# A change to a kernel

A Trainium2 kernel in raw Bass. Each change is traced through the code before it is run; then its result is given, and at the end why.

## The inputs

From the reference program:

~~~python
D_MODEL = 1024
BATCH = 1
SEQ = 512
DEPTH = 2
GRID_W = 64
CTX_LEN = 256
N_MIXERS = 3
N_MOD = 9
D_FF = 2816
EPS = 1e-6
N_FOURIER_GROUPS = 4
D_CONV = D_MODEL
CONV_K = 31
N_HEADS = 16
HEAD_DIM = D_MODEL // N_HEADS
WIN_R = 8
WIN_C = 16
Q_BLOCK_C = 16
K_BAND_C = 32
N_COL_BLOCKS = GRID_W // Q_BLOCK_C
NEG_INF = -1e30
N_LAYERS_A = len(range(0, DEPTH, N_MIXERS))
N_LAYERS_B = len(range(1, DEPTH, N_MIXERS))
N_LAYERS_C = len(range(2, DEPTH, N_MIXERS))
kernel_name = "hybrid_fnet_conformer_natten_prefix_dit"
_drawn_inputs = setup_inputs
def setup_inputs(seed: int = 0) -> dict:
    key = jax.random.key(seed)
    ks = jax.random.split(key, 24)
    D = D_MODEL
    def nrm(k, shape, s):
        return jax.random.normal(k, shape, jnp.float32) * s
    return {
        "x": nrm(ks[0], (BATCH, SEQ, D), 1.0),
        "c": nrm(ks[1], (BATCH, D), 1.0),
        "ctx": nrm(ks[2], (BATCH, CTX_LEN, D), 1.0),
        "c_ctx": nrm(ks[3], (D,), 1.0),
        "w_mod": nrm(ks[4], (DEPTH, D, N_MOD * D), 0.5 * D ** -0.5),
        "b_mod": nrm(ks[5], (DEPTH, N_MOD * D), 0.02),
        "w_ff_in": nrm(ks[6], (DEPTH, 2, D, 2 * D_FF), D ** -0.5),
        "w_ff_out": nrm(ks[7], (DEPTH, 2, D_FF, D), D_FF ** -0.5),
        "fnet_w_out": nrm(ks[8], (N_LAYERS_A, D, D), D ** -0.5),
        "fnet_b_out": nrm(ks[9], (N_LAYERS_A, D), 0.02),
        "conv_w_in": nrm(ks[10], (N_LAYERS_B, D, 2 * D_CONV), D ** -0.5),
        "conv_b_in": nrm(ks[11], (N_LAYERS_B, 2 * D_CONV), 0.02),
        "conv_w_dw": nrm(ks[12], (N_LAYERS_B, CONV_K, D_CONV), CONV_K ** -0.5),
        "conv_b_dw": nrm(ks[13], (N_LAYERS_B, D_CONV), 0.02),
        "conv_ln_g": 1.0 + nrm(ks[14], (N_LAYERS_B, D_CONV), 0.02),
        "conv_ln_b": nrm(ks[15], (N_LAYERS_B, D_CONV), 0.02),
        "conv_w_out": nrm(ks[16], (N_LAYERS_B, D_CONV, D), D_CONV ** -0.5),
        "conv_b_out": nrm(ks[17], (N_LAYERS_B, D), 0.02),
        "na_w_qkv": nrm(ks[18], (N_LAYERS_C, D, 3 * D), D ** -0.5),
        "na_q_gain": 1.0 + nrm(ks[19], (N_LAYERS_C, HEAD_DIM), 0.02),
        "na_k_gain": 1.0 + nrm(ks[20], (N_LAYERS_C, HEAD_DIM), 0.02),
        "na_rpb": nrm(ks[21], (N_LAYERS_C, N_HEADS, 2 * WIN_R - 1, 2 * WIN_C - 1), 0.1),
        "na_w_o": nrm(ks[22], (N_LAYERS_C, D, D), D ** -0.5),
    }
def setup_inputs(seed=0):
    import zlib
    import numpy as np
    out = dict(_drawn_inputs(seed))
    spreads = {}
    factors = {'fnet_b_out': 8.0,
     'conv_b_in': 8.0,
     'conv_b_dw': 8.0,
     'conv_ln_g': 8.0,
     'conv_ln_b': 8.0,
     'conv_b_out': 8.0}
    for name, (base, spread) in spreads.items():
        noise = np.random.default_rng([zlib.crc32(name.encode()), seed]).standard_normal(out[name].shape)
        drawn = base * np.exp(spread * noise) if base else spread * noise
        out[name] = __import__('jax').numpy.asarray(drawn.astype(out[name].dtype))
    for name, factor in factors.items():
        out[name] = (out[name] * factor).astype(out[name].dtype)
    return out
~~~

## The kernel

This version passes the check below. Parts that the changes do not touch are left out, as marked.

~~~python
from contextlib import ExitStack
import numpy as np
import concourse.bass as bass
from concourse import mybir
F32 = mybir.dt.float32
F32R = mybir.dt.float32r
ALU = mybir.AluOpType
ACT = mybir.ActivationFunctionType
P = 128
EPS = 1e-6
N_GROUPS = 4
def hybrid_backbone(nc, x, c, w_mod, b_mod, w_ff_in, w_ff_out, fnet_w_out, fnet_b_out, conv_w_in,
                    conv_b_in, conv_w_dw, conv_b_dw, conv_ln_g, conv_ln_b, conv_w_out, conv_b_out,
                    dft_pair, dft_tail, out):
    T = x.shape[1]
    D = x.shape[2]
    KD = D // P
    TC = T // P
    FF = w_ff_out.shape[2]
    NI = FF // (2 * P)
    TAPS = conv_w_dw.shape[1]
# ... lines 22 to 28 left out
    HEAD = 4
    ROWS = 2 * NMU
    HEAD_ROW = ROWS - HEAD
    FF_UNIT0 = [HEAD, HEAD + NI + 1, HEAD + 2 * (NI + 1), None]
# ... lines 33 to 42 left out
    def before(ch, taps, less=0):
        return sum(len(t) - less for t in taps[:ch])
    TERMS = 4
    FFA, FNET, FFB, FFC, CONV, FFD = range(6)
    FF_PHASE = [FFA, FFB, FFC, FFD]
# ... lines 48 to 51 left out
    UP, DOWN, DOWN_LAST, FIRST = {}, {}, {}, {}
    WO_UNITS = {}
    x_, y_, z_ = 0, 1, 2
    FIRST[FFA] = [place(x_), place(y_)]
    for ph, f in ((FFA, 0), (FNET, None), (FFB, 1), (FFC, 2), (CONV, None), (FFD, 3)):
# ... lines 57 to 65 left out
        elif ph == FNET:
            TABLE_TAIL = place(z_)
# ... lines 68 to 70 left out
        else:
            CONV_UNITS = FIRST[ph] + [place((x_, y_, z_)[ch % 3]) for ch in range(2, KD)]
            WO_UNITS[ph] = [place(z_), place(x_), place(y_), place(z_)]
            FIRST[nxt] = [place(x_), place(y_)]
    PAIR = {FFA: 0, FNET: NI, FFB: NI + 3, FFC: 2 * NI + 3, CONV: 3 * NI + 3, FFD: 3 * NI + 9}
    TAIL = {FFA: 0, FNET: NI, FFB: NI + 1, FFC: 2 * NI + 1, FFD: 3 * NI + 1}
    HB = {"x": 0, FFA: KD}
    PROJ = [(o, None) for o in range(KD - 2)] + [(o, hf) for hf in range(2) for o in (KD - 2, KD - 1)]
    for prev, nxt, updates in ((FFA, FNET, KD * (NI + 1)), (FNET, FFB, len(PROJ)), (FFB, FFC, KD * (NI + 1)),
                               (FFC, CONV, KD * (NI + 1)), (CONV, FFD, len(PROJ))):
        HB[nxt] = HB[prev] + updates
    HN = [1, 2, 3, 4, 6]
    NORM_MOD = [4, 4, 6, 6, 7]
    NORM_FF = {1: 0, 3: 1, 4: 2}
    NORM_PROJ = {2: FNET, 6: CONV}
    HALF_ADDS = KD - 2
    HT = T // 2
    HALF = [slice(0, HT), slice(HT, T)]
    def last_round_h(f):
        return HB[FF_PHASE[f]] + KD * (NI - 1)
    def h_ready(n, hf, o):
        if n in NORM_FF:
            return last_round_h(NORM_FF[n]) + KD * hf + o + 1
        first = HB[NORM_PROJ[n]]
        return first + o + 1 if o < KD - 2 else first + KD - 2 + 2 * hf + (o - KD + 2) + 1
# ... lines 96 to 101 stand in the diff
    IN_ORDER = list(range(KD))
    OUT_ORDER = [(2 * hf + t, half) for hf in range(2) for half in range(2) for t in range(2)]
    OUT_BY_ACT = [0, 1, 2, 3, 5, 7]
    ctx = ExitStack()
    with ctx:
# ... lines 107 to 112 left out
        a_lo = sb("a_lo", [P, KD, T], F32R)
        p_hi = sb("p_hi", [P, 2, 2, T], F32R)
        p_lo = sb("p_lo", [P, 2, 2, T], F32R)
        w_hi = [sb(f"w_hi{b}", [P, 16, P], F32R) for b in range(3)]
        w_lo = [sb(f"w_lo{b}", [P, 16, P], F32R) for b in range(3)]
        raw_pair = [sb(f"raw_pair{s}", [P, 16, 2, P]) for s in range(2)]
# ... lines 119 to 164 left out
        ps = [ctx.enter_context(nc.psum_tensor(f"bank{b}", [P, 512], F32)) for b in range(8)]
        TOK_BANK, RSTD_BANK, MEAN_BANK, MOD_BANK, Y_SUM_BANK = 4, 5, 6, 7, 7
        HEAD_BANK = {2: 2, 3: 3}
# ... lines 168 to 174 left out
        SEQ_BANKS = [(4, 6)] * (N_GROUPS - 1) + [(1, 2)]
# ... lines 176 to 188 left out
        s_take = sem("chunk_for_h_ready")
        s_h = sem("h_chunk_updated")
        s_w_hi = [sem(f"w_hi_ready{b}") for b in range(3)]
        s_w = [sem(f"w_ready{b}") for b in range(3)]
# ... lines 193 to 198 left out
        s_mod_row = sem("mod_rows_updated")
        s_mod_t = sem("mod_transposed")
        s_mod = sem("mod_ready")
        s_gate = sem("gate_ready")
        s_gu = sem("gate_up_ready")
# ... lines 204 to 229 left out
        s_half_a = [sem(f"half_a_ready{hf}") for hf in range(2)]
# ... lines 231 to 263 left out
        def _(sp):
            def load_pair(pair, cols0, cols1):
                dst = raw_pair[pair % 2][:].rearrange("p (s k) j n -> p s k (j n)", s=2)
                sp.dma_start(dst[:, 0], cols0).then_inc(s_pair_in[pair % 2], 16)
                sp.dma_start(dst[:, 1], cols1).then_inc(s_pair_in[pair % 2], 16)
# ... lines 269 to 277 left out
            def fourier_pair(pair):
                sp.dma_start(raw_pair[pair % 2][:].rearrange("p a j n -> p (a j n)"),
                             dft_pair).then_inc(s_pair_in[pair % 2], 32)
# ... lines 281 to 286 left out
            def mod_loads(unit, layer, col):
                for half, src in enumerate(mod_unit(layer, col)):
                    sp.wait_ge(s_mod_mac, unit * 8 - 24 + 4 * (half + 1))
                    sp.dma_start(raw_mod[:, half], src).then_inc(s_mod_in[half], 16)
            for t in range(TC):
                sp.dma_start(x_rows[:, t], x[0, t * P:(t + 1) * P, :]).then_inc(s_x_in, 16)
            def head_load(unit):
                for half, src in enumerate(mod_unit(0, unit * MU)):
                    sp.dma_start(head_rows[unit][:, 4 * half:4 * half + 4], src).then_inc(
# ... lines 296 to 305 left out
            for half, src in enumerate(mod_unit(0, HEAD * MU)):
                sp.dma_start(raw_mod[:, half], src).then_inc(s_mod_in[half], 16)
            sp.wait_ge(s_mod_mac, 2 * KD)
            ff_pair(0, 1, 1)
            def converted(unit):
                sp.wait_ge(s_w[unit[0]], unit[1] + 1)
            def ff_step(f, i, unit, layer, col, load_up):
                if load_up is not None:
                    sp.wait_ge(s_w[UP[f][1][0]], i + (UP[f][1][1] + 1))
                    load_up()
                if not isinstance(i, int) or i > 0:
                    sp.wait_ge(s_w[DOWN[f][0]], i + DOWN[f][1])
# ... lines 318 to 324 left out
            def feed_forward(f, next_pairs):
                first = PAIR[FF_PHASE[f]]
                u0 = FF_UNIT0[f]
# ... lines 328 to 381 left out
            for n, (t, half) in enumerate(OUT_ORDER):
                sp.wait_ge(s_out_row, n + 1)
                sp.dma_start(out[0, t * P:(t + 1) * P, half * 512:(half + 1) * 512],
                             out_rows[0][:, t, half * 512:(half + 1) * 512]).then_inc(s_out, 16)
            sp.wait_ge(s_out, 16 * 2 * TC)
        @block.gpsimd
        def _(pool):
# ... lines 389 to 398 left out
            def square_add(n, hf, o):
                hs, r = HALF[hf], HN.index(n)
# ... lines 401 to 439 left out
        def _(act):
            def pair_hi(unit, pair, j):
                b = unit[0]
                act.wait_ge(s_pair_in[pair % 2], 32 * (pair // 2 + 1))
                act.activation(w_hi[b][:], raw_pair[pair % 2][:, :, j, :], ACT.Copy).then_inc(s_w_hi[b], 1)
            def down_hi(b, loads):
                act.wait_ge(s_down_in, loads)
                act.activation(w_hi[b][:], raw_down[:], ACT.Copy).then_inc(s_w_hi[b], 1)
# ... lines 448 to 482 left out
            def half_square(n, hf, o):
                hs, r = HALF[hf], HN.index(n)
# ... lines 485 to 488 left out
                act.activation(tmp_a[:, o % 2, hs], h[:, d, hs], ACT.Square).then_inc(s_half_sq[hf], 1)
# ... lines 490 to 493 left out
            def half_hi(n, hf, k, layer, v):
                hs = HALF[hf]
# ... lines 496 to 498 left out
            def ff_norm(n, layer, v, next_hi_unit, among=None):
                f = NORM_FF[n]
                act.activation(table_dummy[:], eps_col[:], ACT.Sqrt)
                act.wait_ge(s_take, last_round_h(f))
                next_hi_unit()
                for o in range(KD):
                    half_square(n, 0, o)
                for o in range(3):
                    half_square(n, 1, o)
                half_std(n, 0)
                half_square(n, 1, 3)
                for k in range(4):
                    half_hi(n, 0, k, layer, v)
                    half_square(n, 1, 4 + k)
                if among is None:
                    for k in range(4, KD):
                        half_hi(n, 0, k, layer, v)
                    half_std(n, 1)
                    for k in range(KD):
                        half_hi(n, 1, k, layer, v)
                    return
                act.wait_ge(s_half_rb[0], 1)
                act.activation(sq_sum[:, HALF[0]], rstd_bank(n, 0), ACT.Copy).then_inc(s_rstd_copy, 1)
                half_std(n, 1)
                for k in range(4):
                    half_hi(n, 1, k, layer, v)
                for hf in range(2):
                    for k in (4, 5):
                        half_hi(n, hf, k, layer, v)
                among()
                for hf in range(2):
                    for k in (6, 7):
                        half_hi(n, hf, k, layer, v)
# ... lines 532 to 553 left out
            def silu(f, i, ch):
                act.wait_ge(s_gu, i * 2 + (2 * NI * f + ch + 1))
                act.activation(tmp_a[:, ch], ps[2 * ch][:], ACT.Silu).then_inc(s_silu, 1)
            def product_hi(f, i, ch, par):
                act.wait_ge(s_prod, i * 2 + (2 * NI * f + ch + 1))
                act.activation(p_hi[:, par, ch], tmp_b[:, ch], ACT.Copy).then_inc(s_p_hi, 1)
            def next_hi(f, i, ch, par):
                pair = PAIR[FF_PHASE[f]] + par + 1
                act.wait_ge(s_pair_in[pair % 2], (i - par) * 16 + 32 * (pair // 2 + 1))
                b = UP[f][ch][0]
                act.activation(w_hi[b][:], raw_pair[pair % 2][:, :, ch, :], ACT.Copy).then_inc(s_w_hi[b], 1)
# ... lines 565 to 583 left out
            def feed_forward(f, next_unit):
                u0 = FF_UNIT0[f]
# ... lines 586 to 616 left out
            act.wait_ge(s_mod, 2)
# ... lines 618 to 638 left out
            act.wait_ge(s_take, HB[FNET] + 2)
            pair_hi(WO_UNITS[FNET][3], PAIR[FNET] + 2, 1)
            act.wait_ge(s_take, HB[FNET] + 4)
# ... lines 642 to 684 left out
            for j in range(3):
                pair_hi(units[j], PAIR[CONV] + 4 + j // 2, j % 2)
            squares(5, y_conv)
            modulated(5, ACT.Silu, vecs[:, LN_G:LN_G + KD], vecs[:, LN_B:LN_B + KD])
            act.wait_ge(s_take, HB[CONV] + 2)
            pair_hi(units[3], PAIR[CONV] + 5, 1)
            act.wait_ge(s_take, HB[CONV] + 4)
            pair_hi(FIRST[FFD][0], PAIR[FFD], 0)
            project_norm(6, 1, 6, lambda: pair_hi(FIRST[FFD][1], PAIR[FFD], 1))
            feed_forward(3, None)
            for n, (t, half) in enumerate(OUT_ORDER):
                if n in OUT_BY_ACT:
# ... lines 697 to 699 left out
                    act.activation(out_rows[0][:, t, half * 512:(half + 1) * 512],
                                   ps[n % 4][:], ACT.Copy).then_inc(s_out_row, 1)
        @block.vector
        def _(dve):
            def pair_lo(unit, pair, j):
                b, use = unit
# ... lines 706 to 711 stand in the diff
                dve.tensor_tensor(w_lo[b][:], raw_down[:], w_hi[b][:].bitcast(F32),
                                  ALU.subtract).then_inc(s_w[b], 1)
            def mod_mac(unit, half_ready, rows):
                for k in range(KD):
# ... lines 716 to 727 left out
            def mod_lo(unit):
                dve.wait_ge(s_mod_hi, unit + 1)
                dve.tensor_tensor(mod_acc_lo[:], mod_acc[:], mod_acc_hi[:].bitcast(F32),
                                  ALU.subtract).then_inc(s_mod_split, 1)
            def mod_half_ready(loads):
                def ready(half):
                    dve.wait_ge(s_mod_in[half], loads)
# ... lines 735 to 737 left out
            def mod_row(unit):
                dve.wait_ge(s_mod_sum, unit + 1)
                if not isinstance(unit, int) or unit > 0:
                    dve.wait_ge(s_mod_row, unit)
                dve.scalar_tensor_tensor(out=mod_rows[:], in0=ps[MOD_BANK][0:ROWS, :],
                                         scalar=ident[0:ROWS, bass.ds(unit, 1)], in1=mod_rows[:],
                                         op0=ALU.mult, op1=ALU.add).then_inc(s_mod_row, 1)
# ... lines 745 to 749 left out
            def row_range_columns(call, row0, row1, unit0):
# ... lines 751 to 754 left out
                dve.tensor_tensor(cols[0], src, cols[1], ALU.add).then_inc(s_mod, 1)
# ... lines 756 to 775 left out
            def normed(n, src, after=()):
                q = n // 5
                def lo(k):
                    dve.wait_ge(s_a_full, KD * q + k + 1)
                    dve.tensor_tensor(a_lo[:, k], tmp_c[:, k % 2], a_hi[:, k].bitcast(F32),
                                      ALU.subtract).then_inc(s_a, 1)
# ... lines 782 to 801 left out
            def half_normed(n, hf, k, layer, v):
                hs, r = HALF[hf], HN.index(n)
                if k == 0:
                    dve.wait_ge(s_half_rb[hf], r + 1)
                    dve.wait_ge(s_mod, NORM_MOD[r])
                copied = n == 1 and hf == 0 and k >= 4
                if copied:
                    dve.wait_ge(s_rstd_copy, 1)
                if k >= 4:
                    dve.wait_ge(s_half_a[hf], KD * r + k - 3)
                dve.scalar_tensor_tensor(out=half_tmp(k)[:, hs], in0=h[:, k, hs],
                                         scalar=mod[:, layer, (v + 1) * KD + k:(v + 1) * KD + k + 1],
                                         in1=sq_sum[:, hs] if copied else rstd_bank(n, hf), op0=ALU.mult, op1=ALU.mult).then_inc(s_half_t[hf], 1)
            def half_lo(n, hf, k, layer, v):
                hs = HALF[hf]
                dve.wait_ge(s_half_hi[hf], KD * HN.index(n) + k + 1)
                dve.scalar_tensor_tensor(out=a_lo[:, k, hs], in0=half_tmp(k)[:, hs],
                                         scalar=mod[:, layer, v * KD + k:v * KD + k + 1],
                                         in1=a_hi[:, k, hs].bitcast(F32), op0=ALU.add,
                                         op1=ALU.subtract).then_inc(s_half_a[hf], 1)
            def half_chunks(n, hf, ks, layer, v):
                for k in ks:
                    half_normed(n, hf, k, layer, v)
                    if k > ks[0]:
                        half_lo(n, hf, k - 1, layer, v)
# ... lines 827 to 836 stand in the diff
                    flush_half(f, 1, d)
                half_rstd(n, 0)
                flush_half(f, 1, 3)
# ... lines 840 to 857 stand in the diff
                half_chunks(n, 0, range(4, 6), layer, v)
                half_chunks(n, 1, range(4, 6), layer, v)
                among()
                half_chunks(n, 0, range(6, 8), layer, v)
                half_chunks(n, 1, range(6, 8), layer, v)
            def gated(f, i, ch, par):
                gate_product(f, i, ch)
                product_lo(f, i, ch, par)
# ... lines 866 to 868 left out
            def product_lo(f, i, ch, par):
                dve.wait_ge(s_p_hi, i * 2 + (2 * NI * f + ch + 1))
                dve.tensor_tensor(p_lo[:, par, ch], tmp_b[:, ch], p_hi[:, par, ch].bitcast(F32),
                                  ALU.subtract).then_inc(s_p, 1)
            def flush(f, done, d):
                dve.wait_ge(s_take, done * KD + (HB[FF_PHASE[f]] + d + 1))
                dve.scalar_tensor_tensor(out=h[:, d], in0=ps[4 + d % 4][:], scalar=half_gate[:, f, d:d + 1],
                                         in1=h[:, d], op0=ALU.mult, op1=ALU.add).then_inc(s_h, 1)
            def flush_half(f, hf, d):
                hs = HALF[hf]
                dve.wait_ge(s_take, last_round_h(f) + KD * hf + d + 1)
                dve.scalar_tensor_tensor(out=h[:, d, hs], in0=ps[4 + d % 4][:, hs], scalar=half_gate[:, f, d:d + 1],
                                         in1=h[:, d, hs], op0=ALU.mult, op1=ALU.add).then_inc(s_h, 1)
            def next_lo(f, i, ch, par):
                b, use = UP[f][ch]
# ... lines 884 to 891 stand in the diff
                    mod_lo(unit)
                gated(f, i, 0, par)
                if last_step:
                    down_lo(DOWN_LAST[f])
                else:
# ... lines 897 to 902 stand in the diff
                for d in range(KD):
                    flush(f, i - 1, d)
                if not last_step:
                    next_lo(f, i, 1, par)
                elif next_unit is not None:
                    pair_lo(next_unit[0], next_unit[1], 0)
            def feed_forward(f, next_unit):
                u0 = FF_UNIT0[f]
                if u0 is not None:
                    ring_mac(u0)
                gate_product(f, 0, 0)
                next_lo(f, 0, 0, 0)
                if u0 is not None:
                    mod_lo(u0 - 2)
                product_lo(f, 0, 0, 0)
                if u0 is not None:
                    mod_mac(u0 - 1, mod_half_ready(16 * (u0 + 2 - HEAD)), ring_rows)
                gated(f, 0, 1, 0)
                next_lo(f, 0, 1, 0)
                if u0 is not None:
# ... lines 923 to 930 stand in the diff
                    dve.wait_ge(s_mod, GATE_MOD[f])
                    dve.tensor_scalar(half_gate[:, f], mod[:, la, v * KD:(v + 1) * KD], 0.5, None,
                                      ALU.mult).then_inc(s_gate, 1)
                    dve.wait_ge(s_gate, f + 1)
                def step(i, par, with_unit, after_down=None):
                    ff_step(f, i, par, i + (u0 - 1) if with_unit else None, isinstance(i, int) and i == NI - 1,
                            next_unit, after_down)
# ... lines 938 to 943 left out
            def project(n, layer, v, after, first_lo_unit):
                ph = NORM_PROJ[n]
                def update(e):
                    o, hf = PROJ[e]
                    d, hs = WO_ORDER[o], slice(0, T) if hf is None else HALF[hf]
                    dve.wait_ge(s_take, HB[ph] + e + 1)
                    dve.scalar_tensor_tensor(out=h[:, d, hs], in0=ps[o % 4][:, hs],
                                             scalar=mod[:, layer, 5 * KD + d:5 * KD + d + 1], in1=h[:, d, hs],
# ... lines 952 to 957 left out
                update(6)
                first_lo_unit()
                update(7)
                update(8)
# ... lines 962 to 975 stand in the diff
                dve.tensor_tensor(mix_bias[:, layer], mod[:, layer, 5 * KD:6 * KD], vecs[:, col:col + KD],
                                  ALU.mult).then_inc(s_bias, 1)
                dve.wait_ge(s_bias, (KD + 1) * layer + 1)
                for d in range(KD):
# ... lines 980 to 988 left out
            def head_mac(unit):
                def ready(half):
                    dve.wait_ge(s_head_in[2 * unit + half], 16)
                mod_mac(unit, ready, lambda k: head_rows[unit][:, k])
            def head_row(unit):
                dve.wait_ge(s_head_sum, unit - 1)
                if unit == 2:
                    dve.wait_ge(s_mod_row, 1)
# ... lines 997 to 1012 left out
            mod_row(1)
# ... lines 1014 to 1024 left out
            pair_lo(FIRST[FFA][0], 0, 0)
            mod_columns(0)
            normed(0, h, [(4, lambda: pair_lo(FIRST[FFA][1], 0, 1))])
            feed_forward(0, (FIRST[FNET][0], PAIR[FNET]))
            def spectrum_lo(g):
# ... lines 1030 to 1036 stand in the diff
                if g + 1 < N_GROUPS:
                    spectrum_lo(g + 1)
                for cc in range(2):
                    dve.wait_ge(s_f_hi, 2 * g + cc + 1)
                    dve.tensor_tensor(a_lo[:, 2 * g + cc], ps[SEQ_BANKS[g][cc]][:], a_hi[:, 2 * g + cc].bitcast(F32),
                                      ALU.subtract).then_inc(s_f, 1)
                if g == N_GROUPS - 2:
                    pair_lo(WO_UNITS[FNET][0], PAIR[FNET] + 1, 0)
                if g == N_GROUPS - 1:
                    pair_lo(WO_UNITS[FNET][1], PAIR[FNET] + 1, 1)
                    pair_lo(WO_UNITS[FNET][2], PAIR[FNET] + 2, 0)
            project(2, 0, 6, [(2, lambda: pair_lo(WO_UNITS[FNET][3], PAIR[FNET] + 2, 1)),
# ... lines 1049 to 1057 stand in the diff
                    dve.wait_ge(s_sig, ch + 1)
                    if ch >= 3:
                        dve.wait_ge(s_term, before(ch - 2, POOL_TAPS))
                    dve.scalar_tensor_tensor(out=u_pad[:, ch % 3, HALO:HALO + T], in0=ps[2 * (ch % 2)][:],
                                             scalar=vecs[:, B_IN + ch:B_IN + ch + 1], in1=tmp_a[:, ch % 2],
                                             op0=ALU.add, op1=ALU.mult).then_inc(s_u, 1)
                    if ch + 2 < KD:
                        pair_lo(CONV_UNITS[ch + 2], PAIR[CONV] + (ch + 2) // 2, ch % 2)
                if ch == 0:
                    continue
# ... lines 1068 to 1073 left out
                for j, tap in enumerate(DVE_TAPS[c1]):
                    src, w = u_pad[:, c1 % 3, tap:tap + T], wdw[:, c1, tap:tap + 1]
                    if j == 0 and apart:
                        dve.tensor_scalar(even, src, w, None, ALU.mult).then_inc(s_tap, 1)
                        continue
# ... lines 1079 to 1106 left out
            for d in range(KD):
                dve.tensor_tensor(y_conv[:, d], y_conv[:, d], ps[MEAN_BANK][:],
                                  ALU.subtract).then_inc(s_center, 1)
# ... lines 1110 to 1129 left out
        def _(pe):
# ... lines 1131 to 1134 left out
            def mod_sum(unit):
                pe.wait_ge(s_mod_split, unit + 1)
                pe.matmul(ps[MOD_BANK][0:ROWS, :], ones_r[:], mod_acc_hi[:], start=True, stop=False,
                          skip_group_check=True)
                pe.matmul(ps[MOD_BANK][0:ROWS, :], ones_r[:], mod_acc_lo[:], start=False, stop=True,
                          skip_group_check=True).then_inc(s_mod_sum, 1)
            def mod_transpose(call):
                pe.wait_ge(s_mod_row, MOD_CALLS[call][1])
                bank = ps[MOD_T_BANK[call]]
                for j in range(UC):
                    ins = pe.transpose(bank[:, j * ROWS:(j + 1) * ROWS], mod_rows[:, j * P:(j + 1) * P],
                                       ident[0:ROWS, 0:ROWS])
                ins.then_inc(s_mod_t, 1)
            def head_sum(unit):
                for half in range(2):
                    pe.wait_ge(s_head_in[2 * unit + half], 16)
                    for k in range(4 * half, 4 * half + 4):
                        ins = pe.matmul(ps[HEAD_BANK[unit]][0:ROWS, :], silu_c[:, k:k + 1].to_broadcast([P, ROWS]),
                                        head_rows[unit][:, k], start=k == 0, stop=k == KD - 1)
                ins.then_inc(s_head_sum, 1)
            def token_sums(n):
                pe.wait_ge(s_sq_sum, ADDS * (n // 5 + 1))
                for t in range(TC):
                    ins = pe.matmul(ps[TOK_BANK][:, t:t + 1], sq_sum[:, t * P:(t + 1) * P], ones[:, 0:1],
                                    start=True, stop=True, skip_group_check=True)
                ins.then_inc(s_tok, 1)
            def spread_rstd(n):
                for t in range(TC):
                    pe.wait_ge(s_diag, TC * (n // 5) + t + 1)
                    ins = pe.matmul(ps[RSTD_BANK][:, t * P:(t + 1) * P], ones[:], diag[:, t], start=True,
                                    stop=True, skip_group_check=True)
                ins.then_inc(s_rb, 1)
            def half_sums(n, hf):
                r, bank = HN.index(n), tok_bank(n, hf)
                pe.wait_ge(s_half_add[hf], HALF_ADDS * (r + 1))
                pe.wait_ge(s_half_sq[hf], KD * (r + 1))
                for t in range(2):
                    tok = slice((2 * hf + t) * P, (2 * hf + t + 1) * P)
                    pe.matmul(bank[:, t:t + 1], sq_sum[:, tok], ones[:, 0:1], start=True, stop=False,
                              skip_group_check=True)
                    ins = pe.matmul(bank[:, t:t + 1], tmp_a[:, (KD - 1) % 2, tok], ones[:, 0:1], start=False,
                                    stop=True, skip_group_check=True)
                ins.then_inc(s_half_tok[hf], 1)
            def half_spread(n, hf):
                r, bank = HN.index(n), rstd_bank(n, hf)
                for t in range(2):
                    pe.wait_ge(s_half_diag[hf], 2 * r + t + 1)
                    ins = pe.matmul(bank[:, t * P:(t + 1) * P], ones[:], diag[:, 2 * hf + t], start=True, stop=True,
                                    skip_group_check=True)
# ... lines 1184 to 1189 stand in the diff
                    for s in range(2):
                        tile_hi, tile_lo = w_hi[b][:, s * KD + k], w_lo[b][:, s * KD + k]
                        pe.matmul(ps[banks + s][:, hs], tile_hi, a_hi[:, k, hs], start=k == 0, stop=False,
# ... lines 1193 to 1207 stand in the diff
                    for ch, (b, use) in enumerate(units):
                        if hf == 0:
                            pe.wait_ge(s_w[b], use + 1)
# ... lines 1211 to 1217 stand in the diff
                    for s in range(2):
                        tile_hi, tile_lo = w_hi[b][:, s * KD + k], w_lo[b][:, s * KD + k]
                        pe.matmul(ps[banks + s][:], tile_hi, a_hi[:, k], start=k == 0, stop=False,
                                  skip_group_check=True)
                        pe.matmul(ps[banks + s][:], tile_lo, a_hi[:, k], start=False, stop=False,
                                  skip_group_check=True)
                    if waits_a:
                        pe.wait_ge(s_a, k + 1)
# ... lines 1226 to 1239 stand in the diff
                for d in range(KD):
                    if d >= 4:
# ... lines 1242 to 1247 stand in the diff
                        ins = product(ps[4 + d % 4][:], w_hi[b][:, j * KD + d], w_lo[b][:, j * KD + d],
                                      p_hi[:, par, j], p_lo[:, par, j], j == 0, j == 1)
                    ins.then_inc(s_take, 1)
            def feed_forward(f, n):
                u0 = FF_UNIT0[f]
                if f == 0:
                    up(f, 0, 0, True)
# ... lines 1255 to 1271 stand in the diff
                        if late_unit:
                            pe.wait_ge(s_mod_row, u0)
# ... lines 1274 to 1280 stand in the diff
                        step(r * 2 + (2 + odd), odd, f < 3)
                for i in range(2 + 2 * LOOP_STEPS[f], NI):
                    step(i, i % 2, f < 3 and i <= UNIT_STEPS[f])
                b, use = DOWN_LAST[f]
                pe.wait_ge(s_w[b], use + 1)
                pe.wait_ge(s_p, 2 * NI * (f + 1))
            def last_down(f, hf, ds):
                hs, b = HALF[hf], DOWN_LAST[f][0]
                for d in ds:
                    pe.wait_ge(s_h, last_round_h(f) + KD * hf + d - 3)
                    for j in range(2):
                        ins = product(ps[4 + d % 4][:, hs], w_hi[b][:, j * KD + d], w_lo[b][:, j * KD + d],
                                      p_hi[:, 0, j, hs], p_lo[:, 0, j, hs], j == 0, j == 1)
                    ins.then_inc(s_take, 1)
            def last_round(f, n):
                last_down(f, 0, range(4))
                mod_transpose(2 if f == 0 else 3 + f)
                last_down(f, 0, range(4, KD))
                last_down(f, 1, range(4))
                half_sums(n, 0)
                last_down(f, 1, range(4, 6))
                half_spread(n, 0)
                last_down(f, 1, range(6, KD))
            def project(uses, order_waits, n):
                first = HB[NORM_PROJ[n]]
                for e, (o, hf) in enumerate(PROJ):
                    b, use = uses[o // 2]
                    hs, dd = slice(0, T) if hf is None else HALF[hf], o % 2
                    if dd == 0 and hf != 1:
                        pe.wait_ge(s_w[b], use + 1)
                    if o >= 4:
                        pe.wait_ge(s_h, first + (o - 3 if hf != 1 else e - 1))
                    for k in range(KD):
                        if o == 0:
                            pe.wait_ge(*order_waits(k))
                        ins = product(ps[o % 4][:, hs], w_hi[b][:, dd * KD + k], w_lo[b][:, dd * KD + k],
# ... lines 1317 to 1325 stand in the diff
                         ident[0:KD, 0:KD]).then_inc(s_c_t, 1)
            pe.wait_ge(s_x_in, 16 * TC)
            for d in range(KD):
                if d >= 4:
                    pe.wait_ge(s_h, d - 3)
                for t in range(TC):
                    ins = pe.transpose(ps[d % 4][:, t * P:(t + 1) * P], x_rows[:, t, d * P:(d + 1) * P], ident[:])
                ins.then_inc(s_take, 1)
# ... lines 1334 to 1336 left out
            mod_sum(0)
# ... lines 1338 to 1343 left out
            for k in range(KD):
                ins = pe.transpose(ps[6][:, 256 + 32 * k:256 + 32 * k + TAPS], wdw_rows[:, k],
                                   ident[0:TAPS, 0:TAPS])
            ins.then_inc(s_vec_t, 1)
            spread_rstd(0)
            head_sum(3)
            pe.wait_ge(s_mod_row, 1)
# ... lines 1351 to 1356 left out
            pe.wait_ge(s_w[b_chan], FIRST[FNET][0][1] + 1)
            th = [w[b_chan][:].rearrange("p (z k a) n -> p z k (a n)", z=2, k=2)[:, 0] for w in (w_hi, w_lo)]
            def channel_dft(g):
                for t in range(TC):
# ... lines 1361 to 1365 left out
                    for k in range(2):
                        kk = 2 * g + k
                        if t % 2 == 0:
                            pe.wait_ge(s_half_a[t // 2], kk + 1)
                        tok = slice(t * P, (t + 1) * P)
                        ins = product(ps[t][:], a_hi[:, kk, tok], a_lo[:, kk, tok], th[0][:, k], th[1][:, k],
                                      k == 0, k == 1)
                    ins.then_inc(s_spec, 1)
            def sequence_dft(g):
# ... lines 1375 to 1378 left out
                for t in range(TC):
                    if g == 0 and t % 2 == 0:
                        b, use = (FIRST[FNET][1], TABLE_TAIL)[t // 2]
                        pe.wait_ge(s_w[b], use + 1)
# ... lines 1383 to 1385 left out
                    for cc in range(2):
                        for s in range(2):
                            ch = slice(s * GW + cc * P, s * GW + (cc + 1) * P)
                            ins = product(ps[SEQ_BANKS[g][cc]][:], y_hi[:, t, ch], y_lo[:, t, ch], tabs[0][:, s],
                                          tabs[1][:, s], t == 0 and s == 0, t == TC - 1 and s == 1)
                    ins.then_inc(s_seq, 1)
# ... lines 1392 to 1401 left out
            def conv_taps(ch):
# ... lines 1403 to 1406 left out
                for j, tap in enumerate(PE_TAPS[ch]):
                    pe.wait_ge(s_diag_tap, before(ch, PE_TAPS) + j + 1)
                    ins = pe.matmul(ps[4 + ch % 2][:], tap_matrix(ch, j), u_pad[:, ch % 3, tap:tap + T],
                                    start=j == 0, stop=j == n - 1, skip_group_check=True)
                ins.then_inc(s_pe_tap, 1)
            for ch in range(KD):
                b, use = CONV_UNITS[ch]
                if ch == 0:
                    first_two(CONV_UNITS[0:2], 4, s_cgu)
                elif ch >= 2:
                    pe.wait_ge(s_w[b], use + 1)
# ... lines 1418 to 1428 left out
            def out_transpose(n):
                t, half = OUT_ORDER[n]
                pe.wait_ge(s_h, last_round_h(3) + KD * (n // 4) + 4 * half + 4)
                if n >= 4:
                    pe.wait_ge(s_out_row, n - 3)
                for j in range(4):
                    ins = pe.transpose(ps[n % 4][:, j * P:(j + 1) * P], h[:, 4 * half + j, t * P:(t + 1) * P], ident[:])
                ins.then_inc(s_out_t, 1)
# ... lines 1437 to 1443 left out
def dft_tables(T, D):
# ... lines 1445 to 1455 left out
    pair = np.stack([unit0, unit1], axis=2).reshape(P, -1)
# ... lines 1457 to 1460 left out
def kernel(**inputs):
# ... lines 1462 to 1471 left out
    pair, tail = dft_tables(shape[1], shape[2])
# ... lines 1473 to 1478 left out
~~~

## The check

Each version is built for the chip and then run in the instruction-level simulator with its race detector on. The run must end, and the outputs must be finite and agree with the reference within bounds. A version can fail by a data race, a semaphore race, a deadlock, NaN or inf, wrong values, a read of memory that it has not written, or a refusal by the build. The simulator fills memory that was never written with NaN and refuses most reads of bytes that still belong to an earlier tile. The race detector takes semaphore waits and drains, with what follows from them, as order. Queue order serves between TensorE's matmuls and transposes, except in the row-tile case below; on another engine it does not order a compute instruction's write after an earlier compute instruction's read, whatever the distance. It also counts as data races, when nothing orders them, two engines on one PSUM bank and 32-partition quadrant, reads included; two matmuls from different row tiles of one tiling mode into one bank and quadrant; and two Pool instructions in which different Q7 cores both read or both write the same 16 partitions, the cores being counted from each operand's start partition. A wait on an engine's compute instruction covers its earlier compute instructions. Most reads of SBUF or PSUM bytes last written under another tensor's name are refused, padding included.

## Change 1, to the kernel above

~~~diff
--- before.py
+++ after.py
@@ -96,6 +96,7 @@
     MOD_CALLS = [(0, 2, 0), (2, 4, HEAD), (4, NI + 3, HEAD + 2), (NI + 3, NI + 5, NI + 5),
                  (NI + 5, 2 * NI + 4, NI + 7), (2 * NI + 4, 2 * NMU - 2, 2 * NI + 6)]
     MOD_T_BANK = [0, 6, 0, 6, 0, 0]
+    COLUMN_STEPS = 2
     GATE_MOD = [3, 5, 6, 7]
     ADDS = KD - 1
     WO_ORDER = [4 * q + j + 2 * dd for q in range(2) for j in range(2) for dd in range(2)]
@@ -706,6 +707,14 @@
                 dve.wait_ge(s_w_hi[b], use + 1)
                 dve.tensor_tensor(w_lo[b][:], raw_pair[pair % 2][:, :, j, :], w_hi[b][:].bitcast(F32),
                                   ALU.subtract).then_inc(s_w[b], 1)
+            def pair_lo_part(unit, pair, j, part):
+                b, use = unit
+                half = slice(8 * part, 8 * part + 8)
+                dve.wait_ge(s_w_hi[b], use + 1)
+                ins = dve.tensor_tensor(w_lo[b][:, half], raw_pair[pair % 2][:, half, j, :],
+                                        w_hi[b][:, half].bitcast(F32), ALU.subtract)
+                if part == 1:
+                    ins.then_inc(s_w[b], 1)
             def down_lo(unit):
                 b, use = unit
                 dve.wait_ge(s_w_hi[b], use + 1)
@@ -827,10 +836,13 @@
                 half_lo(n, hf, ks[-1], layer, v)
             def ff_norm(n, layer, v, call, next_lo_unit, among=None):
                 f = NORM_FF[n]
-                for d in range(4):
+                flush_half(f, 0, 0)
+                flush_half(f, 0, 1)
+                next_lo_unit(0)
+                for d in range(2, 5):
                     flush_half(f, 0, d)
-                next_lo_unit()
-                for d in range(4, KD):
+                next_lo_unit(1)
+                for d in range(5, KD):
                     flush_half(f, 0, d)
                 mod_columns(call)
                 for d in range(3):
@@ -840,18 +852,17 @@
                 for k in range(4):
                     half_normed(n, 0, k, layer, v)
                     flush_half(f, 1, 4 + k)
-                    if k > 0:
-                        half_lo(n, 0, k - 1, layer, v)
                 if among is None:
-                    half_normed(n, 0, 4, layer, v)
-                    half_lo(n, 0, 3, layer, v)
-                    for k in range(5, KD):
-                        half_normed(n, 0, k, layer, v)
-                        half_lo(n, 0, k - 1, layer, v)
-                    half_lo(n, 0, KD - 1, layer, v)
+                    for k in range(4):
+                        half_lo(n, 0, k, layer, v)
+                        half_normed(n, 0, 4 + k, layer, v)
                     half_rstd(n, 1)
+                    for k in range(4, KD):
+                        half_lo(n, 0, k, layer, v)
                     half_chunks(n, 1, range(KD), layer, v)
                     return
+                for k in range(3):
+                    half_lo(n, 0, k, layer, v)
                 half_lo(n, 0, 3, layer, v)
                 half_rstd(n, 1)
                 half_chunks(n, 1, range(4), layer, v)
@@ -884,8 +895,8 @@
                 pair_lo((b, i + (use + 1)), PAIR[FF_PHASE[f]] + par + 1, ch)
             def ff_step(f, i, par, unit, last_step, next_unit, after_down):
                 down_lo((DOWN[f][0], i + (DOWN[f][1] - 1)))
-                if after_down is not None:
-                    after_down()
+                if after_down is not None and FF_UNIT0[f] is not None:
+                    mod_row(FF_UNIT0[f] - 1)
                 if unit is not None:
                     mod_mac(unit, mod_half_ready(i * 16 + 16 * (FF_UNIT0[f] - HEAD + 2)), ring_rows)
                 if unit is not None and after_down is not None:
@@ -897,6 +908,8 @@
                     next_lo(f, i, 0, par)
                 if unit is not None and after_down is None:
                     mod_lo(unit)
+                if after_down is not None:
+                    after_down()
                 gated(f, i, 1, par)
                 if unit is not None:
                     mod_row(unit)
@@ -923,8 +936,6 @@
                     mod_row(u0 - 2)
                     mod_lo(u0 - 1)
                 def gate_columns():
-                    if u0 is not None:
-                        mod_row(u0 - 1)
                     if f < 2:
                         mod_columns(1 + 2 * f)
                     la, v = f // 2, 2 if f % 2 == 0 else 8
@@ -962,14 +973,14 @@
                 half_rstd(n, 0)
                 for k in range(3):
                     half_normed(n, 0, k, layer, v)
-                    if k > 0:
-                        half_lo(n, 0, k - 1, layer, v)
                 update(9)
-                for k in range(3, KD):
-                    half_normed(n, 0, k, layer, v)
-                    half_lo(n, 0, k - 1, layer, v)
-                half_lo(n, 0, KD - 1, layer, v)
+                half_normed(n, 0, 3, layer, v)
+                for k in range(4):
+                    half_lo(n, 0, k, layer, v)
+                    half_normed(n, 0, 4 + k, layer, v)
                 half_rstd(n, 1)
+                for k in range(4, KD):
+                    half_lo(n, 0, k, layer, v)
                 half_chunks(n, 1, range(KD), layer, v)
             def add_mixer_bias(layer, col):
                 dve.wait_ge(s_mod, (4, 7)[layer])
@@ -1030,7 +1041,7 @@
                 for t in range(TC):
                     dve.wait_ge(s_y_hi, TC * g + t + 1)
                     dve.tensor_tensor(y_lo[:, t], ps[t][:], y_hi[:, t].bitcast(F32), ALU.subtract).then_inc(s_y, 1)
-            ff_norm(1, 0, 3, 2, lambda: pair_lo(FIRST[FNET][1], PAIR[FNET], 1), lambda: spectrum_lo(0))
+            ff_norm(1, 0, 3, 2, lambda part: pair_lo_part(FIRST[FNET][1], PAIR[FNET], 1, part), lambda: spectrum_lo(0))
             down_lo(TABLE_TAIL)
             add_mixer_bias(0, B_FNET)
             for g in range(N_GROUPS):
@@ -1049,9 +1060,9 @@
                               (5, lambda: pair_lo(FIRST[FFB][0], PAIR[FFB], 0))],
                     lambda: pair_lo(FIRST[FFB][1], PAIR[FFB], 1))
             feed_forward(1, (FIRST[FFC][0], PAIR[FFC]))
-            ff_norm(3, 1, 0, 4, lambda: pair_lo(FIRST[FFC][1], PAIR[FFC], 1))
+            ff_norm(3, 1, 0, 4, lambda part: pair_lo_part(FIRST[FFC][1], PAIR[FFC], 1, part))
             feed_forward(2, (FIRST[CONV][0], PAIR[CONV]))
-            ff_norm(4, 1, 3, 5, lambda: pair_lo(FIRST[CONV][1], PAIR[CONV], 1))
+            ff_norm(4, 1, 3, 5, lambda part: pair_lo_part(FIRST[CONV][1], PAIR[CONV], 1, part))
             add_mixer_bias(1, B_OUT)
             for ch in range(KD + 1):
                 if ch < KD:
@@ -1184,6 +1195,7 @@
                 ins.then_inc(s_half_rb[hf], 1)
             def in_half(b, banks, n, hf, waits_a):
                 hs, r = HALF[hf], HN.index(n)
+                lo_apart = waits_a and hf == 0
                 for k in range(KD):
                     if waits_a:
                         pe.wait_ge(s_half_hi[hf], KD * r + k + 1)
@@ -1193,15 +1205,23 @@
                                   skip_group_check=True)
                         pe.matmul(ps[banks + s][:, hs], tile_lo, a_hi[:, k, hs], start=False, stop=False,
                                   skip_group_check=True)
+                    if lo_apart:
+                        if k == 4:
+                            half_sums(n, 1)
+                        continue
                     if waits_a:
                         pe.wait_ge(s_half_a[hf], KD * r + k + 1)
                     for s in range(2):
                         ins = pe.matmul(ps[banks + s][:, hs], w_hi[b][:, s * KD + k], a_lo[:, k, hs], start=False,
                                         stop=k == KD - 1, skip_group_check=True)
-                    if waits_a and hf == 0 and k == 2:
-                        half_sums(n, 1)
-                    if waits_a and hf == 0 and k == 5:
-                        half_spread(n, 1)
+                if lo_apart:
+                    for k in range(KD):
+                        pe.wait_ge(s_half_a[hf], KD * r + k + 1)
+                        for s in range(2):
+                            pe.matmul(ps[banks + s][:, hs], w_hi[b][:, s * KD + k], a_lo[:, k, hs], start=False,
+                                      stop=k == KD - 1, skip_group_check=True)
+                    half_spread(n, 1)
+                    return None
                 return ins
             def first_two(units, n, done):
                 for hf in range(2):
@@ -1211,7 +1231,7 @@
                         ins = in_half(b, 2 * ch, n, hf, ch == 0)
                         if hf == 1:
                             ins.then_inc(done, 1)
-            def in_chunk(b, banks, waits_a, done):
+            def in_chunk(b, banks, waits_a, done, mid_unit=None):
                 for k in range(KD):
                     if waits_a:
                         pe.wait_ge(s_a_hi, k + 1)
@@ -1226,14 +1246,17 @@
                     for s in range(2):
                         ins = pe.matmul(ps[banks + s][:], w_hi[b][:, s * KD + k], a_lo[:, k], start=False,
                                         stop=k == KD - 1, skip_group_check=True)
+                    if k == 3 and mid_unit is not None:
+                        pe.wait_ge(s_mod_row, mid_unit)
+                        mod_sum(mid_unit)
                 ins.then_inc(done, 1)
-            def up(f, i, ch, waits_a):
+            def up(f, i, ch, waits_a, mid_unit=None):
                 b, use = UP[f][ch]
                 pe.wait_ge(s_w[b], i + (use + 1))
                 if not (isinstance(i, int) and i == 0):
                     pe.wait_ge(s_prod, i * 2 + (2 * NI * f + ch - 1))
-                in_chunk(b, 2 * ch, waits_a, s_gu)
-            def down(f, done, par, unit):
+                in_chunk(b, 2 * ch, waits_a, s_gu, mid_unit)
+            def down(f, done, par, unit, columns=None):
                 b = DOWN[f][0]
                 pe.wait_ge(s_w[b], done + (DOWN[f][1] + 1))
                 pe.wait_ge(s_p, done * 2 + (2 * NI * f + 2))
@@ -1242,6 +1265,8 @@
                         pe.wait_ge(s_h, done * KD + (HB[FF_PHASE[f]] + d - 3))
                     else:
                         pe.wait_ge(s_h, done * KD + (HB[FF_PHASE[f]] + d - 3))
+                    if d == 2 and columns is not None:
+                        pe.wait_ge(s_mod, columns)
                     if d == 3 and unit is not None:
                         pe.wait_ge(s_mod_row, unit + 1)
                     for j in range(2):
@@ -1255,17 +1280,11 @@
                     up(f, 0, 1, False)
                 else:
                     first_two(UP[f], n, s_gu)
-                if u0 is not None:
-                    pe.wait_ge(s_mod_row, u0 - 2)
-                    mod_sum(u0 - 2)
                 def step(i, par, with_unit, late_unit=False):
-                    up(f, i, 0, False)
-                    if late_unit:
-                        pe.wait_ge(s_mod_row, u0 - 1)
-                        mod_sum(u0 - 1)
-                        if f < 2:
-                            mod_transpose(1 + 2 * f)
-                    up(f, i, 1, False)
+                    up(f, i, 0, False, u0 - 2 if late_unit else None)
+                    up(f, i, 1, False, u0 - 1 if late_unit else None)
+                    if late_unit and f < 2:
+                        mod_transpose(1 + 2 * f)
                     unit = None
                     if with_unit:
                         unit = i + (u0 - 1)
@@ -1274,7 +1293,7 @@
                         else:
                             pe.wait_ge(s_h, i * KD + (HB[FF_PHASE[f]] - KD))
                         mod_sum(unit)
-                    down(f, i - 1, 1 - par, unit)
+                    down(f, i - 1, 1 - par, unit, GATE_MOD[f] if late_unit and f < COLUMN_STEPS else None)
                 step(1, 1, f < 3, late_unit=f < 3)
                 with pe.Fori(0, LOOP_STEPS[f]) as r:
                     for odd in range(2):
@@ -1317,9 +1336,9 @@
                                       a_hi[:, k, hs], a_lo[:, k, hs], k == 0, k == KD - 1)
                         if e == 8 and k == 3:
                             half_sums(n, 0)
+                        if e == 9 and k == 0:
+                            half_spread(n, 0)
                     ins.then_inc(s_take, 1)
-                    if e == 8:
-                        half_spread(n, 0)
             pe.wait_ge(s_const, 8)
             pe.wait_ge(s_c_in, 16)
             pe.transpose(ps[MOD_BANK][:, C_COL:C_COL + KD], vec_rows[C_COL:C_COL + KD],
~~~

### Trace

1. Hunks in order.
- `COLUMN_STEPS = 2` added.
- `pair_lo_part` writes `w_lo[b]` in two halves of 8 tiles; only part 1 increments `s_w[b]`.
- DVE `ff_norm`: low halves go after flushes 1 and 4, and `half_lo` 0..3 move behind `half_normed` 3. With no `among`, `half_rstd(n, 1)` precedes `half_lo` 4..7.
- DVE `ff_step`: `mod_row(u0 - 1)` takes the old first place. `after_down()` moves behind `next_lo` of channel 0.
- DVE `project` gets the same lo reordering.
- The lambdas take `part`.
- PE `in_half`: lo matmuls form a second loop, `half_sums(n, 1)` sits at k == 4, and `half_spread(n, 1)` at the end.
- PE `in_chunk`/`up` get `mid_unit`; `down` waits on `s_mod` at d == 2; `mod_transpose` follows the second `up` of step 1.
- PE `project`: `half_spread(n, 0)` moves into e == 9 after k == 0.

2. `pair_lo_part`. Operands are [P, 8, P] in all three places, in SBUF, so they are legal. Part 0 waits `s_w_hi[b] >= use + 1`, and so does part 1. Does a PE read of tiles 0..7 have an order? PE waits `s_w[b]`, raised by part 1, and a wait on a compute instruction covers the engine's earlier compute instructions. The refill of `raw_pair` is gated by the same count. On ACT, `next_hi_unit()` comes right after `act.wait_ge(s_take, last_round_h(f))`, a count met before flush 0, so part 0 after flush 1 cannot starve.

3. Flush order is 0, 1, then 2..4, then 5..7. `s_h` therefore still counts d in order, as `last_down` (`... + d - 3`) needs. `mod_columns(call)` still follows flush 7.

4. `half_tmp` reuse. `half_normed(4+k)` waits `s_half_a[hf] >= KD*r + k + 1`. For k = 0: `half_lo(0)` is issued just before and gives KD*r+1. For k = 3: `half_lo(3)` precedes `half_normed(7)`. `half_lo(k)` itself waits for `s_half_hi` k+1, so ACT has read the slot too. In the `among` branch lo 0,1,2,3 run before `half_chunks(n, 0, range(4, 6))`, whose waits need 1 and 2.

5. Does `half_rstd(n, 1)` ahead of lo 4..7 make a cycle with PE? PE's first loop waits only `s_half_hi[0]` up to 8, fed by normed 0..7, all issued before `half_rstd`. `half_sums(n, 1)` at k == 4 needs hi 5, the squares and the adds. On ACT in `ff_norm`, squares 4..7 of half 1 are interleaved with hi 0..3, and `half_std(n, 1)` comes after hi 7. So sums, std, rstd and lo 4..7 run in that order. PE's second loop then sees `s_half_a[0]` reach KD*r+8, and `half_spread` follows. `half_chunks(n, 1)` waits `s_half_rb` after that. No cycle.

6. For n = 2 and 6 the ACT order in `project_norm` is left out. A `half_std(n, 1)` placed before hi 4 would block; nothing printed shows one.

7. Accumulation in `in_half`: banks 0 and 1 get `start=k == 0` on the hi tile of k = 0 only, and all lo matmuls have start False. `half_sums` sat inside this open group before at k == 2, in the same bank. Half 1 starts on these banks only after half 0 of both channels is complete, so clearing bits there loses nothing. `return None` is harmless: `first_two` uses `ins` only for hf == 1, where `lo_apart` is false.

8. Bank conflict of `half_sums(n, 1)` now that `s_half_a >= 3` is gone from before it? The flushes of banks 4..7 end before `half_normed(4)` on DVE, and hi 5 depends on that. `s_half_sq[1]` needs every `h` chunk as well. The `half_spread` wait is stronger than before (lo 7 instead of lo 5).

9. Step 1 of the feed-forward, f = 0, u0 = 4. PE `up(0,1,0)` needs `next_lo(0,0,0)` and `gate_product(0,0)`; both are on DVE before any wait for unit 2's sum. At k == 3, `s_mod_row >= 2`, and `mod_sum(2)` waits split 3 from `mod_lo(2)`, which follows `next_lo`. DVE `mod_row(2)` waits sum 3, now supplied. `up(0,1,1)` needs `next_lo(0,1)` and product 2, both ahead of `mod_row(2)`. Its middle waits `s_mod_row >= 3` and split 4, from `mod_row(2)` and `mod_lo(3)`. ACT's place for these units is left out; its inputs come ahead of what it could block.

10. `mod_transpose(1)` waits `s_mod_row >= 4`: DVE `mod_row(3)` after `down_lo`, which needs sum 4 from the middle of `up(0,1,1)`. Next come `mod_mac(4)` and `mod_lo(4)`. The write of `mod_acc_lo` in `mod_lo(4)` is after `mod_sum(3)` read it, because `mod_row(3)` waited for sum 4.

11. Is `mod_rows` overwritten under the transpose? `mod_row(4)` is issued after `after_down()`, where the columns call consumes the transposed bank. For f = 2 there is no transpose here, yet `mod_row(u0 - 1)` still runs; for f = 3 the None test skips it.

12. Bank 6: `mod_transpose(1)` writes it, and DVE now reads it after channel 0's work, while PE goes on to `down`. d = 0 and 1 use banks 4 and 5, `mod_sum(4)` uses bank 7, and d = 2 uses bank 6. The line `if d == 2 and columns is not None: pe.wait_ge(s_mod, columns)` asks for 3. The constants put call 1 at 3, since ACT waits 2 earlier and `NORM_MOD` has 4 after call 2. For f = 1: call 3, count 5, `s_mod_row >= NI + 5 = u0`. The Trainium skill's PSUM page makes any two engines on one bank and quadrant an error, reads included; this wait closes it.

13. Does the d == 2 wait lock? DVE reaches the columns after `gated(f, 1, 0)` and `next_lo`, needing the first `up`, the middle of the second and the transpose, all issued earlier on PE. `mod_row(4)` then meets PE's d == 3 wait of 5, since `mod_sum(4)` preceded `down`. `half_gate` is still written, with its wait on `s_gate`, before the first flush.

14. `project`: at e == 9 PE waits for 8 updates. `half_spread(n, 0)` needs diag from `half_rstd(n, 0)`, which DVE issues after `update(8)`, needing take e = 8, already counted. DVE's `update(9)` follows normed 0..2, which need the spread; the spread precedes take 9. No cycle. The open group is in bank 3, whose half-0 read `update(7)` has finished. The rstd bank was already read beside bank 3's e == 9 writes, so it is a different bank.

15. Weighing: no race, cycle or lost bit appears on the printed lines. The riskiest access is DVE's later read of bank 6 beside `down`, closed by the `s_mod` wait at d == 2. The unprinted ACT order for norms 2 and 6 is the residual risk. The forecast is a pass.

Verdict before the run: it passes the check (chance of passing: 82 in 100).

### Result

The version passed the check.

## Why change 1 passed

A near version failed with a data race:

~~~text
PsumBankConflict: PSUM bank conflict (core 0): DVE READ(bank6) and the earlier PE WRITE(bank6) both use PSUM bank 6, partitions 0-31, and nothing orders them: the earlier instruction is PE instruction #296 and engine DVE is only synchronized with PE instructions through #276.
Prior Instruction I-5603 :  PE Matmult out=[dt.float32@bank6_set:[[512, 128], [1, 512]]] in=[dt.float32r@p_lo_set+512:[[2048, 128], [1, 512]], dt.float32r@w_hi2_set+1280:[[2048, 128], [1, 128]]] start_tensor_calc=False stop_tensor_calc=True tile_size=(128, 128) tile_position=(0, 0)  update:S[chunk_for_h_ready]++1
[cut]
~~~

From that version to this one:

~~~diff
--- before.py
+++ after.py
@@ -97,4 +97,5 @@
                  (NI + 5, 2 * NI + 4, NI + 7), (2 * NI + 4, 2 * NMU - 2, 2 * NI + 6)]
     MOD_T_BANK = [0, 6, 0, 6, 0, 0]
+    COLUMN_STEPS = 2
     GATE_MOD = [3, 5, 6, 7]
     ADDS = KD - 1
@@ -908,7 +909,7 @@
                 if unit is not None and after_down is None:
                     mod_lo(unit)
-                gated(f, i, 1, par)
                 if after_down is not None:
                     after_down()
+                gated(f, i, 1, par)
                 if unit is not None:
                     mod_row(unit)
@@ -1256,5 +1257,5 @@
                     pe.wait_ge(s_prod, i * 2 + (2 * NI * f + ch - 1))
                 in_chunk(b, 2 * ch, waits_a, s_gu, mid_unit)
-            def down(f, done, par, unit):
+            def down(f, done, par, unit, columns=None):
                 b = DOWN[f][0]
                 pe.wait_ge(s_w[b], done + (DOWN[f][1] + 1))
@@ -1265,4 +1266,6 @@
                     else:
                         pe.wait_ge(s_h, done * KD + (HB[FF_PHASE[f]] + d - 3))
+                    if d == 2 and columns is not None:
+                        pe.wait_ge(s_mod, columns)
                     if d == 3 and unit is not None:
                         pe.wait_ge(s_mod_row, unit + 1)
@@ -1291,5 +1294,5 @@
                             pe.wait_ge(s_h, i * KD + (HB[FF_PHASE[f]] - KD))
                         mod_sum(unit)
-                    down(f, i - 1, 1 - par, unit)
+                    down(f, i - 1, 1 - par, unit, GATE_MOD[f] if late_unit and f < COLUMN_STEPS else None)
                 step(1, 1, f < 3, late_unit=f < 3)
                 with pe.Fori(0, LOOP_STEPS[f]) as r:
~~~

The weak place is bank 6. For f = 0 and 1, `mod_transpose(1 + 2 * f)` writes it (`MOD_T_BANK` gives 6), and DVE reads it in `mod_columns`, called from `after_down()`. PE meanwhile goes on to `down(f, 0, 0, unit)`. Its d = 2 round writes `ps[4 + d % 4]`, which is bank 6 again. The waits of `down` do not cover the read: `s_p` asks only for step 0's products, and at d = 2 the `s_h` wait asks for `HB[FF_PHASE[f]] - 1`, a count reached before step 0's flushes. The d = 3 wait on `s_mod_row` comes one round late.

What orders the pair is `if d == 2 and columns is not None: pe.wait_ge(s_mod, columns)`, with `GATE_MOD[f]` = 3 and 5, reached only when the columns call has incremented `s_mod`.

The near version lacks this wait. Its message names a PE write of bank6 with `w_hi2_set+1280`, which is tile 10 = 1 * 8 + 2, and `p_lo_set+512`, which is par 0, j 1: the last matmul of d = 2. DVE is synchronized only through #276. Two matmuls of `mod_sum` and three rounds of six, if `product` issues three, make exactly 20, so #276 is likely the last transpose.

The rule comes from the message and the PSUM page: two engines on one bank and quadrant must be ordered.

On a chip. No chip run of this version is shown, and a pass in the simulator leaves that open.

The trace in hindsight. Step 12 decided it: bank 6 is written at d = 2, read by the columns, and held by the `s_mod` wait; the near run fails at exactly that round. Step 7 has a false phrase: `half_sums` sat "in the same bank". `tok_bank` is left out, and `half_sums` uses `start=True`, which by the PSUM page clears the bits of its bank and quadrants; in bank 0 or 1 it would drop the open group's sums, so it must be another bank. Step 6 rested on the left-out ACT order for norms 2 and 6; the pass settles that it does not block. Step 9 left ACT's placement open, and the pass settles that too. The other recounted numbers hold, 8 updates at e == 9 and rows 4 and NI + 5 among them.

To carry over. When a PSUM read on one engine is moved later past another engine's work, find that engine's first later access to that bank, read or write, here d = 2 of `down`, and check that a wait that covers the read, here the one on `s_mod`, stands before it, not one round after.
